# A change to a kernel

A Trainium2 kernel in raw Bass. Each change is traced through the code before it is run; then its result is given, and at the end why.

## The inputs

From the reference program:

~~~python
D_MODEL = 1024
BATCH = 1
SEQ = 512
DEPTH = 2
HEAD_DIM = 64
N_GROUP_HEADS = 4
GROUP_WIDTH = N_GROUP_HEADS * HEAD_DIM
N_MIXERS = 4
MIX_WIDTH = N_MIXERS * GROUP_WIDTH
ROPE_THETA = 500000.0
ROPE_FRACTION = 4
RMS_EPS = 1e-6
MOBA_BLOCK = 256
MOBA_TOPK = 3
MOBA_Q_CHUNK = 16
RWKV_DECAY_LORA = 64
RWKV_A_LORA = 64
RWKV_GATE_LORA = 128
RWKV_LN_EPS = 64e-5
RWKV_SPLITS = [GROUP_WIDTH, RWKV_DECAY_LORA, GROUP_WIDTH, GROUP_WIDTH, RWKV_A_LORA, RWKV_GATE_LORA]
RWKV_WIDTH = sum(RWKV_SPLITS)
SGU_CHUNK = 128
DIFF_QK_DIM = HEAD_DIM // 2
DIFF_Q_BLOCK = 128
DIFF_SUBLN_EPS = 1e-5
A_COLS = 3 * GROUP_WIDTH
B_COLS = RWKV_WIDTH
C_COLS = 2 * GROUP_WIDTH
D_COLS = 3 * GROUP_WIDTH
IN_WIDTH = A_COLS + B_COLS + C_COLS + D_COLS
N_EXPERT_GROUPS = 4
EXPERTS_PER_GROUP = 8
N_EXPERTS = N_EXPERT_GROUPS * EXPERTS_PER_GROUP
EXPERT_TOPK = 2
EXPERT_FF = D_MODEL // 2
MOE_ROW_BLOCK = 128
kernel_name = 'hybrid_moba_rwkv7_sgu_diffattn_hmoe'
~~~

The reference program's inputs, by name, type and shape:

~~~text
x: float32 [1, 512, 1024]
norm1_g: float32 [2, 1024]
w_in: float32 [2, 1024, 3072]
rwkv_mu: float32 [2, 1024]
rwkv_w0: float32 [2, 256]
rwkv_w2: float32 [2, 64, 256]
rwkv_a0: float32 [2, 256]
rwkv_a2: float32 [2, 64, 256]
rwkv_g2: float32 [2, 128, 256]
rwkv_kk: float32 [2, 256]
rwkv_ka: float32 [2, 256]
rwkv_rk: float32 [2, 4, 64]
rwkv_ln_g: float32 [2, 256]
rwkv_ln_b: float32 [2, 256]
sgu_ln_g: float32 [2, 256]
sgu_ln_b: float32 [2, 256]
sgu_w: float32 [2, 4, 128, 128]
sgu_b: float32 [2, 4, 128]
diff_lq1: float32 [2, 32]
diff_lk1: float32 [2, 32]
diff_lq2: float32 [2, 32]
diff_lk2: float32 [2, 32]
diff_subln_g: float32 [2, 64]
w_out: float32 [2, 1024, 1024]
norm2_g: float32 [2, 1024]
router_group_w: float32 [2, 1024, 4]
router_group_b: float32 [2, 4]
router_expert_w: float32 [2, 1024, 32]
router_expert_b: float32 [2, 32]
moe_w_gate: float32 [2, 32, 1024, 512]
moe_w_up: float32 [2, 32, 1024, 512]
moe_w_down: float32 [2, 32, 512, 1024]
final_g: float32 [1024]
~~~

## The kernel

This version passes the check below. Parts that the changes do not touch are left out, as marked.

~~~python
import math
from contextlib import ExitStack
import concourse.bass as bass
from concourse import mybir
import numpy as np
F32 = mybir.dt.float32
I32 = mybir.dt.int32
U8 = mybir.dt.uint8
ALU = mybir.AluOpType
ACT = mybir.ActivationFunctionType
AX = mybir.AxisListType
P = 128
SEQ, D, DEPTH = 512, 1024, 2
NT = SEQ // P
KD = D // P
HEADS, HD, GW = 4, 64, 256
NE, GROUPS, EPG, FF = 32, 4, 8, 512
KF = FF // P
CAP = 64
NOV = (2 * SEQ - NE) // CAP
ROWS = (NE + NOV) * CAP
ZB_N = 4
ZEROING = -(-(NE + NOV) // ZB_N) + -(-NOV // ZB_N)
NR = GROUPS + NE
BN = 512
NEG = -1.0e30
RMS_EPS, SUBLN_EPS, LN_EPS, RWKV_LN_EPS = 1e-6, 1e-5, 1e-5, 64e-5
LOG_DECAY = -math.exp(-0.5)
WARM = 24
UNITS_PER_STEP = [1] * 10 + [1, 0] * 3 + [0, 1] * 8 + [0] * 3
PAIRS = 2 * (SEQ // P)
LEVELS = [1, 2, 4, 8, 16, 32, 64]
def layout(fields):
    at, out = 0, {}
    for name, n in fields:
        out[name] = (at, n)
        at += n
    return out, at
CF, NCF = layout([("ident", P), ("zeros", 3 * P), ("causal", P), ("unit", 4 * P), ("head", P), ("ones", P),
                  ("cosA", NT * 8), ("sinA", NT * 8), ("cosD", NT * 4), ("sinD", NT * 4),
                  ("down4", GROUPS), ("down8", EPG), ("slot0", NE), ("hop", NE), ("blocks", NOV)])
PC, NPC = layout([("g1", KD), ("mu", 8), ("w0", 2), ("a0", 2), ("kk", 2), ("ka", 2), ("rk", 2),
                  ("lng", 2), ("lnb", 2), ("sgub", HEADS), ("g2", KD)])
PR, NPR = layout([("sgug", GW), ("sgub", GW), ("subln", HD), ("lq1", 32), ("lk1", 32), ("lq2", 32),
                  ("lk2", 32), ("lam", 1), ("oml", 1), ("rb", NR)])
def build(nc, x, w_in, w_out, pcol, prow, w2a2, g2, sguT, router, norm2_g, w_gate, w_up, w_down,
          final_g, cf, cm, out):
    ctx, of_layer = ExitStack(), ExitStack()
    with ctx:
        def sb(name, n, dt=F32):
            return ctx.enter_context(nc.sbuf_tensor(name, [P, n], dt))
        def view(t, lo, n, pat=None, **kw):
            v = t[:, lo:lo + n]
            return v.rearrange(pat, **kw) if pat else v
        sems = []
        def sem(name):
            sems.append(of_layer.enter_context(nc.semaphore(name)))
            return sems[-1]
        X = sb("X", NT * D)
        XNTb = sb("XNT", KD * SEQ)
        RING = sb("RING", 6 * 4096)
        TOK = sb("TOK", 4 * 2048)
        XSb = sb("XS", 8 * SEQ)
        SC = sb("SCAN", 4096)
# ... lines 65 to 68 left out
        OMU = sb("OMU", 8)
        OKA = sb("OKA", 2)
        RT = sb("ROUTER", KD * NR)
        SM = sb("SMALL", 300)
        IDX = sb("IDX", 8, I32)
        WT = sb("WT", 8)
        OVI = sb("OVI", NOV + 1, I32)
        PSALL = ctx.enter_context(nc.psum_tensor("banks", [P, 8 * BN], F32))
        PS = [PSALL[:, i * BN:(i + 1) * BN] for i in range(8)]
        def cst(name):
            lo, n = CF[name]
            return CFs[:, lo:lo + n]
        def pc(name, i):
            return PCs[:, PC[name][0] + i:PC[name][0] + i + 1]
        def pr(name):
            lo, n = PR[name]
            return PRs[:, lo:lo + n]
        X3 = X[:, :].rearrange("p (i d) -> p i d", i=NT)
        XNT = XNTb[:, :].rearrange("p (k t) -> p k t", k=KD)
        QKT = view(XNTb, 0, 2048, "p (j t) -> p j t", j=4)
        PB = view(XNTb, 2048, 2048, "p (b m t) -> p b m t", b=2, m=2)
        MT = view(XNTb, 0, 1024, "p (j t) -> p j t", j=2)
        SLOT = [RING[:, s * 4096:(s + 1) * 4096] for s in range(6)]
        SC0 = 3 * 4096
        XN = view(RING, SC0, 4096, "p (i d) -> p i d", i=NT)
        WORK = [view(RING, SC0 + 516 * i, 516) for i in range(7)]
        UB = view(RING, SC0, 4096, "p (u n) -> p u n", u=8)
        DB = view(RING, SC0 + 4096, 1024, "p (u n) -> p u n", u=8)
        EB = view(RING, SC0 + 5120, 1024, "p (u n) -> p u n", u=8)
        MB = view(RING, SC0 + 6144, 1024, "p (u n) -> p u n", u=8)
        FIN = [view(RING, SC0 + 6144 + 512 * i, 512) for i in range(2)]
        TT = view(RING, SC0 + 7168, 1536, "p (w m n) -> p w m n", w=3, m=4)
        ZB = view(RING, SC0 + 8704, 128)
        SA = view(RING, SC0 + 8832, 128)
        ST = view(RING, SC0 + 8960, 128)
        PT = view(RING, SC0 + 9088, 1024, "p (b t) -> p b t", b=2)
        Y = view(RING, SC0 + 10112, 1024, "p (c t) -> p c t", c=2)
        W2A2 = view(RING, SC0 + 11136, 256)
        G2 = view(RING, SC0 + 11392, 256)
        SGT = view(RING, SC0 + 11648, 512, "p (h t) -> p h t", h=HEADS)
        TK = [view(TOK, b * 2048, 2048, "p (i n) -> p i n", i=NT) for b in range(4)]
        QKV = {"A": TK[0], "D": TK[2]}
        BLOCK_TO = [TK[0], TK[1], TK[3], TK[2]]
        VAD, UV = TK[1], TK[3]
        OT = view(TOK, 0, 2048, "p (j t) -> p j t", j=4)
        PB2 = view(TOK, 2 * 2048, 2048, "p (b m t) -> p b m t", b=2, m=2)
        SUBSQ, SUBRS = TK[3][:, 0:2, GW:], TK[3][:, 2:4, GW:]
        zeros_then_causal = CFs[:, CF["zeros"][0]:CF["zeros"][0] + SEQ]
        def pbuf(m, n, h, a):
            if m == "A":
                return PB[:, n % 2, h, :]
            return (PB, PB2)[n % 2][:, h, a, :]
        XS = XSb[:, :].rearrange("p (g t) -> p g t", g=8)
        AR = view(SC, 0, 2048, "p (c m w t) -> p c m w t", c=2, m=4, w=2)
        BT = view(SC, 2048, 1024, "p (c t) -> p c t", c=2)
        KT = view(SC, 3072, 1024, "p (c t) -> p c t", c=2)
# ... lines 125 to 127 left out
        XR, ZT = view(TOK, 0, 1024), view(TOK, 4096, 1024)
        XT = view(TOK, 6144, KD * P, "p (k s) -> p k s", k=KD)
        HS = view(XSb, 0, 256)
        HID = view(XSb, 256, 256)
        HT = view(XSb, 512, 256, "p (j s) -> p j s", j=2)
        YS = [view(XSb, 1280 + b * 512, 512) for b in range(2)]
        YG = [view(TOK, n * 1024, 1024) for n in range(8)]
        RW = view(XSb, 3328, 768)
        PICKS = view(XSb, 1024, (NT + 2) * NE)
        small_at = [0]
        def small(n):
            lo = small_at[0]
            small_at[0] += n
            assert small_at[0] <= 300
            return SM[:, lo:lo + n]
# ... lines 143 to 148 left out
        xslots = nc.dram_tensor("x_slots", (ROWS, D), F32).ap()
        yslots = nc.dram_tensor("y_slots", (ROWS, D), F32).ap()
        xs_e = xslots.rearrange("(e s) d -> e s d", s=CAP)
        ys_e = yslots.rearrange("(e s) d -> e s d", s=CAP)
        def y_rows(e):
            return ys_e[bass.ds(e, 1)].rearrange("a s (n d) -> (a n) s d", n=2)
# ... lines 155 to 158 left out
        const_in = ctx.enter_context(nc.semaphore("const_in"))
        x_in = ctx.enter_context(nc.semaphore("x_in"))
        first_norm = ctx.enter_context(nc.semaphore("first_norm"))
        slots_zeroed = ctx.enter_context(nc.semaphore("slots_zeroed"))
        zero_tile = ctx.enter_context(nc.semaphore("zero_tile"))
        masks_made = ctx.enter_context(nc.semaphore("masks_made"))
        scattered = ctx.enter_context(nc.semaphore("scattered"))
        y2_stored = [ctx.enter_context(nc.semaphore(f"y2_stored{h}")) for h in range(2)]
        gathered = [ctx.enter_context(nc.semaphore(f"gathered{n}")) for n in range(8)]
        with nc.Block() as block:
            @block.sync
            def _(sp):
                sp.dma_start(X3, x.rearrange("b (i p) d -> p (b i) d", p=P)).then_inc(x_in, 16)
                sp.dma_start(CFs[:, :], cf).then_inc(const_in, 16)
                sp.dma_start(SLOT[5][:, 0:14 * P], cm).then_inc(const_in, 16)
                sp.wait_ge(const_in, 32)
            @block.vector
            def _(dve):
                dve.wait_ge(const_in, 32)
                nc.vector.tensor_copy(CMs[:, :], SLOT[5][:, 0:14 * P]).then_inc(masks_made, 1)
                dve.wait_ge(first_norm, 4)
                nc.vector.tensor_scalar(rs1, ss1, 1.0 / D, RMS_EPS, ALU.mult, ALU.add).then_inc(first_norm, 1)
                dve.wait_ge(first_norm, 6)
                nc.vector.reciprocal(rs1, rs1).then_inc(first_norm, 1)
            @block.scalar
            def _(act):
                act.wait_ge(x_in, 16)
                for i in range(NT):
                    nc.scalar.activation(XNTb[:, i * D:(i + 1) * D], X3[:, i, :], ACT.Square,
                                         accum_out=ss1[:, i:i + 1]).then_inc(first_norm, 1)
                act.wait_ge(first_norm, 5)
                nc.scalar.activation(rs1, rs1, ACT.Sqrt).then_inc(first_norm, 1)
            @block.gpsimd
            def _(pool):
                nc.gpsimd.memset(ZT, 0.0).then_inc(zero_tile, 1)
# ... lines 194 to 229 left out
        PROJ = ([("b", g) for g in range(8)] + [("t", (0, 0))] + [("l", n) for n in range(6)]
                + [("n", c) for c in range(2)] + [("t", (0, i)) for i in range(1, NT)]
                + [("t", (b, i)) for b in range(1, 4) for i in range(NT)])
        LATE = PROJ.index(("t", (1, 1)))
# ... lines 234 to 252 left out
        def run_mixers(**do):
            for kind, args in mixer_steps():
                if kind in do:
                    do[kind](*args)
        def copied(*group):
            return PROJ.index(group) - 7
        BLOCK_USED = [4, 8] + [PROJ.index(("t", (b, NT - 1))) + 1 for b in range(4)]
        def mixed(k):
            if k in (2, 3):
                return Y[:, k - 2, :]
            if k in (4, 5):
                return MT[:, k - 4, :]
            return OT[:, k if k < 2 else k - 4, :]
        with nc.Fori(0, DEPTH) as layer:
            with nc.Block() as block:
# ... lines 268 to 286 left out
                    def load(e, h, waits):
                        for m, v in enumerate((wg_v, wu_v, wd_v)):
                            s = (2 + 3 * h + m) % 6
                            sp.wait_ge(*waits[m])
                            src = v[bass.ds(layer * NE + e, 1)]
                            if m < 2:
                                sp.dma_start(SLOT[s], src.rearrange("a p n -> p (a n)")).then_inc(slot_full[s], 16)
                            else:
                                sp.dma_start(SLOT[s].rearrange("p (k d) -> p k d", k=KF),
                                             src.rearrange("a p k d -> p (a k) d")).then_inc(slot_full[s], 16)
# ... lines 297 to 299 left out
                    def load_rows(c):
                        sp.dma_start(XR, xs_2[bass.ds(c, 1)].rearrange("a s d -> s (a d)")).then_inc(rows_full, 16)
                    sp.wait_ge(rows_sent, 1)
                    load_rows(0)
                    with sp.Fori(1, NE // 2) as i:
                        sp.wait_ge(xt_ps, i)
                        load_rows(i)
                        for h in range(2):
                            e = 2 * i + h
                            load(e, h, [(gate_ps, e - 1), (up_ps, e - 1), (y2_ps, e - 1)])
                    sp.wait_ge(routed, 3)
                    nov = sp.value_load(OVI[0:1, NOV:NOV + 1], min_val=0, max_val=NOV)
                    sp.wait_ge(xt_ps, NE // 2)
                    sp.wait_ge(y2_ps, NE - 1)
                    sp.sem_inc(ov_free, 1)
                    with sp.If(nov > 0):
                        with sp.Fori(0, nov) as j:
                            e = sp.value_load(OVI[0:1, bass.ds(j, 1)], min_val=0, max_val=NE - 1)
                            w = layer * NE + e
                            sp.wait_ge(ov_free, j + 1)
                            sp.dma_start(XR[0:CAP, :], xs_e[bass.ds(j + NE, 1)].rearrange("a s d -> s (a d)")).then_inc(ov_rows, 16)
                            sp.dma_start(SLOT[2], wg_v[bass.ds(w, 1)].rearrange("a p n -> p (a n)")).then_inc(ov_in, 16)
                            sp.dma_start(SLOT[3], wu_v[bass.ds(w, 1)].rearrange("a p n -> p (a n)")).then_inc(ov_in, 16)
                            sp.dma_start(SLOT[4].rearrange("p (k d) -> p k d", k=KF),
                                         wd_v[bass.ds(w, 1)].rearrange("a p k d -> p (a k) d")).then_inc(ov_in, 16)
                            sp.wait_ge(ov_out, j + 1)
                            sp.dma_start(y_rows(j + NE), YS[0]).then_inc(ov_st, 16)
                            sp.wait_ge(ov_st, 16 * (j + 1))
                            sp.sem_inc(ov_free, 1)
                    sp.sem_inc(ov_end, 1)
                @block.tensor
                def _(pe):
                    mm, tr = nc.tensor.matmul, nc.tensor.transpose
                    ident = cst("ident")
                    for i in range(NT):
                        pe.wait_ge(n1_scaled, i + 1)
                        for k in range(KD):
                            last = tr(PS[k][:, i * P:(i + 1) * P], XN[:, i, k * P:(k + 1) * P], ident)
                            if i == NT - 1:
                                last.then_inc(n1_turned, 1)
                    def project(g):
                        kind, a = PROJ[g]
                        bank = PS[bank_of[g]]
                        before = [q for q in range(g) if bank_of[q] == bank_of[g]]
                        if before:
                            if before[-1] < 8:
                                pe.wait_ge(xs_mixed, before[-1] + 1)
                            else:
                                pe.wait_ge(proj_copied, before[-1] - 7)
                        if kind == "b":
                            n, j = g // 4, g % 4
                            if j == 0:
                                pe.wait_ge(slot_full[n], 16)
                            w = SLOT[n].rearrange("p (k n) -> p k n", k=KD)
                            for k in range(KD):
                                if g == 0:
                                    pe.wait_ge((n1_copied_a, n1_copied_v)[k % 2], k // 2 + 1)
                                last = mm(bank[:, :], w[:, k, j * P:(j + 1) * P], XNT[:, k, :], start=(k == 0), stop=(k == KD - 1))
                            last.then_inc(proj_ps, 1)
                        elif kind == "t":
                            b, i = a
                            n = b + 2
                            if i == 0:
                                pe.wait_ge(slot_full[n % 3], 16 * (n // 3 + 1))
                            w = SLOT[n % 3].rearrange("p (k n) -> p k n", k=KD)
                            for k in range(KD):
                                last = mm(bank[:, :], XNT[:, k, i * P:(i + 1) * P], w[:, k, :], start=(k == 0), stop=(k == KD - 1))
                            last.then_inc(proj_ps, 1)
                        elif kind == "n":
                            pe.wait_ge(kk_sq, a + 1)
                            mm(bank[:, :], cst("head"), WORK[5 + a][:, 0:SEQ], start=True, stop=True).then_inc(proj_ps, 1)
                        else:
                            w, c = divmod(a, 2)
                            cols = slice(c * P, (c + 1) * P)
                            if a == 0:
                                pe.wait_ge(params_in, 80)
                                pe.wait_ge(lora_in, 1)
                                pe.wait_ge(xs_mixed, 8)
                            if w == 0:
                                last = mm(bank[:, :], W2A2[0:64, cols], XS[0:64, 0, :], start=True, stop=True)
                            elif w == 1:
                                last = mm(bank[:, :], W2A2[64:128, cols], XS[64:128, 0, :], start=True, stop=True)
                            else:
                                pe.wait_ge(lora_in, 2)
                                last = mm(bank[:, :], G2[:, cols], XS[:, 5, :], start=True, stop=True)
                            last.then_inc(proj_ps, 1)
                    for g in range(LATE):
                        project(g)
                    def mix_positions():
                        pe.wait_ge(sgu_v, 1)
                        pe.wait_ge(sgu_w, 1)
                        for i in range(NT):
                            for h in range(HEADS):
                                last = mm(PS[6 + i // 2][:, (i % 2) * GW + h * HD:(i % 2) * GW + (h + 1) * HD],
                                          SGT[:, h, :], UV[:, i, GW + h * HD:GW + (h + 1) * HD], start=True, stop=True)
                        last.then_inc(sgu_ps, 1)
                    def rwkv(c, m, step):
                        s = mix[m]
                        head = lambda t, j: t[j * HD:(j + 1) * HD]
                        v = lambda ch, j: TT[:, 2, ch, j * HD:(j + 1) * HD]
                        hc = lambda j: slice(j * HD, (j + 1) * HD)
                        if step[0] == "P":
                            pe.wait_ge(scan_in, c + 1)
                            if c == 0:
                                pe.wait_ge(proj_copied, LATE - 8)
                            if c:
                                pe.wait_ge(mix["A"]["fin_in"], 4)
                            for u in range(2 * step[1], 2 * step[1] + 2):
                                ch, j = divmod(u, 2)
                                if u >= 2:
                                    pe.wait_ge(s["prod_masked"], u - 1)
                                bank, t = PS[1 + u % 2], slice(ch * P, (ch + 1) * P)
                                ar = head(AR[:, c, ch, :, :], j).rearrange("p w t -> p (w t)")
                                mm(bank[:, 0:256], head(BT[:, c, t], j), ar, start=True, stop=True)
                                mm(bank[:, 256:512], head(KT[:, c, t], j), ar, start=True, stop=True).then_inc(s["prod_ps"], 1)
                            for j in range(2 if step[1] == 3 else 0):
                                for ch in range(4):
                                    last = mm(PS[3 + j][:, ch * P:(ch + 1) * P], head(AR[:, c, ch, 0, :], j),
                                              head(BT[:, c, ch * P:(ch + 1) * P], j), start=True, stop=True)
                                last.then_inc(s["prod_ps"], 1)
                        elif step == "T":
                            pe.wait_ge(s["prod_masked"], 10)
                            for w, src in enumerate((BT[:, c, :], KT[:, c, :], XS[:, 3 + c, :])):
                                for ch in range(4):
                                    last = tr(PS[1 + w][:, ch * P:(ch + 1) * P], src[:, ch * P:(ch + 1) * P], ident)
                                last.then_inc(s["turn_ps"], 1)
                        elif step[0] == "L":
                            n = step[1]
                            for q in range(2):
                                if n == 1:
                                    pe.wait_ge(s["turned"], 3)
                                    pe.wait_ge(s["eye"], 6)
                                else:
                                    pe.wait_ge(s["de_merged"], 4 * (n - 2) + 2 * q + 2)
                                for w in range(4):
                                    u = 4 * q + w
                                    last = mm(PS[1 + q][:, w * P:(w + 1) * P], UB[:, u, 0:P], DB[:, u, :], start=True, stop=True)
                                last.then_inc(s["m1_ps"], 1)
                            for q in range(2):
                                pe.wait_ge(s["m1_copied"], 2 * (n - 1) + q + 1)
                                for side in range(2):
                                    if n == 6 and side == 0:
                                        continue
                                    if n == 6:
                                        pe.wait_ge(s["de_merged"], 20 + q)
                                    elif n > 1 or q > 0:
                                        pe.wait_ge(s["de_merged"], 4 * (n - 1) + 2 * q + side - 1)
                                    for w in range(4):
                                        u = 4 * q + w
                                        if side == 0:
                                            last = mm(PS[3][:, w * P:(w + 1) * P], EB[:, u, :], MB[:, u, :], start=True, stop=True)
                                        else:
                                            last = mm(PS[4][:, w * P:(w + 1) * P], MB[:, u, :], EB[:, u, :], start=True, stop=True)
                                    last.then_inc(s["de_ps"], 1)
                        elif step[0] == "Z":
                            ch = step[1]
                            if ch == 0:
                                pe.wait_ge(s["de_merged"], 22)
                            else:
                                pe.wait_ge(s["s_done"], ch)
                            for j in range(2):
                                last = mm(PS[1][:, hc(j)], UB[:, 2 * ch + j, 256:384], v(ch, j), start=(j == 0), stop=(ch == 0 and j == 1))
                            if ch:
                                last = mm(PS[1][:, 0:P], AR[:, c, ch, 0, :], ST, start=False, stop=True)
                            last.then_inc(s["z_ps"], 1)
                        elif step[0] == "B":
                            ch = step[1]
                            pe.wait_ge(s["z_copied"], ch + 1)
                            for j in range(2):
                                last = mm(PS[2][:, hc(j)], EB[:, 2 * ch + j, :], ZB[:, hc(j)], start=True, stop=True)
                            last.then_inc(s["sa_ps"], 1)
                        elif step[0] == "S":
                            ch = step[1]
                            pe.wait_ge(s["sa_copied"], ch + 1)
                            if ch < 3:
                                mm(PS[4][:, 0:P], TT[:, 0, ch, :], SA, start=True, stop=False)
                                last = mm(PS[4][:, 0:P], TT[:, 1, ch, :], TT[:, 2, ch, :], start=False, stop=True)
                                last.then_inc(s["s_ps"], 1)
                            if ch:
                                pe.wait_ge(s["y_copied"], ch)
                            for j in range(2):
                                u, o = 2 * ch + j, PS[3][j * HD:(j + 1) * HD, 0:P]
                                mm(o, SA[:, hc(j)], UB[:, u, 128:256], start=True, stop=False)
                                last = mm(o, v(ch, j), UB[:, u, 384:512], start=False, stop=(ch == 0))
                            if ch:
                                last = mm(PS[3][:, 0:P], ST, AR[:, c, ch, 1, :], start=False, stop=True)
                            last.then_inc(s["y_ps"], 1)
                        elif step == "F":
                            pe.wait_ge(s["y_copied"], 4)
                            mm(PS[1][:, :], cst("head"), Y[:, c, :], start=True, stop=True).then_inc(s["fin_ps"], 1)
                            pe.wait_ge(s["fin_in"], 1)
                            mm(PS[2][:, :], cst("head"), FIN[0], start=True, stop=True).then_inc(s["fin_ps"], 1)
                            pe.wait_ge(s["fin_sq"], 1)
                            mm(PS[3][:, :], cst("head"), FIN[1], start=True, stop=True).then_inc(s["fin_ps"], 1)
                    def attn(m, u):
                        s, nm = mix[m], 2 if m == "D" else 1
                        if u == 0:
                            pe.wait_ge(roped[m], 2)
                            pe.wait_ge(sgu_done, 1)
                            pe.wait_ge(proj_copied, len(PROJ) - 8)
                            for j in range(4):
                                if j >= 2:
                                    pe.wait_ge(s["qk_copied"], j - 1)
                                for i in range(NT):
                                    last = tr(PS[5 + j % 2][:, i * P:(i + 1) * P], QKV[m][:, i, j * P:(j + 1) * P], ident)
                                last.then_inc(s["qk_ps"], 1)
                            pe.wait_ge(s["qk_copied"], 4)
                        if 2 <= u < PAIRS + 2:
                            n = u - 2
                            hp, i = divmod(n, NT)
                            pe.wait_ge(s["pt_copied"], 2 * n + 2)
                            if n == NT:
                                pe.wait_ge(s["o_done"], 1)
                            elif n == 0 and m == "D":
                                pe.wait_ge(mix["A"]["o_done"], 2)
                            for b in range(i + 1):
                                for h in range(2):
                                    v0 = (0 if m == "A" else GW) + (2 * hp + h) * HD
                                    last = mm(PS[0][h * HD:(h + 1) * HD, i * P:(i + 1) * P], VAD[:, b, v0:v0 + HD],
                                              PT[:, h, b * P:(b + 1) * P], start=(b == 0), stop=(b == i))
                            last.then_inc(s["o_ps"], 1)
                        def turn_probs(n, h):
                            pe.wait_ge(s["probs"], 2 * n + h + 1)
                            if n or h:
                                pe.wait_ge(s["pt_copied"], 2 * n + h)
                            elif m == "D":
                                pe.wait_ge(mix["A"]["pt_copied"], 2 * PAIRS)
                            for b in range(n % NT + 1):
                                last = tr(PS[7][:, b * P:(b + 1) * P], pbuf(m, n, h, nm - 1)[:, b * P:(b + 1) * P], ident)
                            last.then_inc(s["pt_ps"], 1)
                        def scores(n, a):
                            hp, i = divmod(n, NT)
                            w = (i + 1) * P
                            if n or a:
                                pe.wait_ge(s["maxed"], 2 * (nm * n + a))
                            for h in range(2):
                                rows = slice(h * 64 + a * 32, h * 64 + a * 32 + 64 // nm)
                                mm(PS[5 + h][:, 0:w], QKT[rows, hp, i * P:w], QKT[rows, 2 + hp, 0:w],
                                   start=True, stop=True).then_inc(s["scores"], 1)
                        if 1 <= u <= PAIRS:
                            turn_probs(u - 1, 0)
                        if u < PAIRS:
                            scores(u, 0)
                        if 1 <= u <= PAIRS:
                            turn_probs(u - 1, 1)
                        if u < PAIRS and m == "D":
                            scores(u, 1)
                        if m == "D" and u in (PAIRS, PAIRS + 1):
                            j = u - PAIRS
                            pe.wait_ge(sub_sq, j + 1)
                            pe.wait_ge(s["maxed"], 4 * PAIRS)
                            mm(PS[5 + j].rearrange("p (a n) -> p a n", a=2), cst("head"), SUBSQ, start=True, stop=True).then_inc(sub_ps, 1)
                        if m == "D" and u == PAIRS + 2:
                            pe.wait_ge(s["pt_copied"], 2 * PAIRS)
                            pe.wait_ge(s["o_done"], 2)
                            for t in range(2):
                                for i in range(NT):
                                    last = tr(PS[(7, 0)[t]][:, i * P:(i + 1) * P], UV[:, i, t * P:(t + 1) * P], ident)
                                last.then_inc(mt_ps, 1)
                    run_mixers(proj=project, rwkv=rwkv, attn=attn, sgu_out=mix_positions)
                    def turn_x(i):
                        pe.wait_ge(res_added, 5 + i)
                        if i >= 2:
                            pe.wait_ge(n2_copied_a, i - 1)
                            pe.wait_ge(n2_copied_v, i - 1)
                        for k in range(KD):
                            last = tr(PS[2 * (i % 2) + k // 4][:, (k % 4) * P:(k % 4 + 1) * P], X3[:, i, k * P:(k + 1) * P], ident)
                        last.then_inc(n2_turned, 1)
                    def route_logits(i):
                        rw = RT[:, :].rearrange("p (k n) -> p k n", k=KD)
                        pe.wait_ge(n2_copied_a, i + 1)
                        pe.wait_ge(n2_copied_v, i + 1)
                        pe.wait_ge(rt_scaled, 1)
                        for k in range(KD):
                            last = mm(PS[4][:, i * NR:(i + 1) * NR], X2T[:, i, k, :], rw[:, k, :], start=(k == 0), stop=(k == KD - 1))
                        last.then_inc(logits, 1)
                    for n, ks in ((0, (0, 1, 4, 5)), (0, (2, 3, 6, 7)), (1, range(KD))):
                        if n == 0 and ks[0] == 0:
                            pe.wait_ge(mt_a, 2)
                            pe.wait_ge(mix["D"]["fin_in"], 4)
                        elif n == 0:
                            pe.wait_ge(mix["D"]["y_done"], 1)
                            pe.wait_ge(sub_done, 2)
# ... lines 583 to 598 left out
                    for b in range(NT):
                        lo = b + 1 if b else 0
                        mm(PS[2][:, lo * NE:(NT + 1) * NE], cst("ones"), PICKS[:, (lo - b) * NE:(NT + 1 - b) * NE], start=(b == 0), stop=False)
                    mm(PS[2][:, 0:(NT + 1) * NE], before_me, PICKS[:, NE:], start=False, stop=True).then_inc(ranks, 1)
                    for n in range(WARM):
                        mm(PS[5][:, :], ident, XNT[:, n % KD, :], start=True, stop=True)
                    def turn_rows(n, done):
                        rows = XR[0:n, :].rearrange("s (p k) -> s p k", k=KD)
                        for k in range(KD):
                            last = tr(PS[k // 4][:, (k % 4) * P:(k % 4) * P + n], rows[:, :, k], ident[0:n, 0:n])
                        last.then_inc(done, 1)
                    def gate_or_up(w, bank, h):
                        w = w.rearrange("p (k n) -> p k n", k=KD)
                        for k in range(KD):
                            for f in range(2):
                                last = mm(bank[f * CAP:(f + 1) * CAP, 0:256], XT[:, k, h * CAP:(h + 1) * CAP], w[:, k, f * 256:(f + 1) * 256],
                                          start=(k == 0), stop=(k == KD - 1))
                        return last
                    def turn_hidden(done):
                        for j in range(2):
                            last = tr(PS[4][:, j * P:(j + 1) * P], HID[:, j * P:(j + 1) * P], ident)
                        last.then_inc(done, 1)
                    def down(w):
                        w = w.rearrange("p (k d) -> p k d", k=KF)
                        for k in range(KF):
                            f, j = divmod(k, 2)
                            for n in range(2):
                                last = mm(PS[5][n * CAP:(n + 1) * CAP, :], HT[:, j, f * CAP:(f + 1) * CAP], w[:, k, n * BN:(n + 1) * BN],
                                          start=(k == 0), stop=(k == KF - 1))
                        return last
                    full0 = (3, 3, 2, 0, 0, 0)
                    def weights(m, i, h):
                        slot = (2 + 3 * h + m) % 6
                        pe.wait_ge(slot_full[slot], 16 * (i + full0[slot] + 1))
                        return SLOT[slot]
# ... lines 634 to 654 left out
                    expert(NE // 2 - 1, 0)
                    expert(NE // 2 - 1, 1, last=True)
                    nov = pe.value_load(OVI[0:1, NOV:NOV + 1], min_val=0, max_val=NOV)
                    with pe.If(nov > 0):
# ... lines 659 to 676 left out
                    def root(t):
                        roots[0] += 1
                        act.wait_ge(root_in, roots[0])
                        ac(t, t, ACT.Sqrt).then_inc(root_out, 1)
# ... lines 681 to 722 left out
                    def decays(c):
                        act.wait_ge(cs_ready, c + 1)
                        if c:
                            act.wait_ge(scan_in, 1)
                        ac(WORK[4], WORK[0], ACT.Exp).then_inc(exps_ready, 1)
                        ac(WORK[2], WORK[0], ACT.Exp, scale=-1.0).then_inc(exps_ready, 1)
# ... lines 729 to 734 left out
                    def gelus():
                        act.wait_ge(lam_in, 1)
                        ac(lamt[:, 0:2], lamt[:, 0:2], ACT.Exp).then_inc(lam_in, 1)
                        act.wait_ge(proj_copied, copied("t", (2, NT - 1)))
                        for t in range(2):
                            ac(UV[:, 2 * t:2 * t + 2, :], UV[:, 2 * t:2 * t + 2, :], ACT.Gelu).then_inc(gelu_done, 1)
                        root(srs)
                    def rwkv(c, m, step):
                        s = mix[m]
                        if step == "T":
                            for w in range(3):
                                act.wait_ge(s["turn_ps"], w + 1)
                                ac(TT[:, w, :, :].rearrange("p m n -> p (m n)"), PS[1 + w][:, :], ACT.Copy).then_inc(s["turned"], 1)
                        elif step[0] == "L":
                            for q in range(2):
                                act.wait_ge(s["m1_ps"], 2 * (step[1] - 1) + q + 1)
                                if step[1] == 1 and c:
                                    act.wait_ge(mix["A"]["y_done"], 1)
                                if step[1] > 1:
                                    act.wait_ge(s["de_ps"], 4 * (step[1] - 2) + 2 * q + 2)
                                ac(MB[:, 4 * q:4 * q + 4, :].rearrange("p u n -> p (u n)"), PS[1 + q][:, :], ACT.Copy).then_inc(s["m1_copied"], 1)
                        elif step[0] == "Z":
                            ch = step[1]
                            act.wait_ge(s["z_ps"], ch + 1)
                            ac(ZB, PS[1][:, 0:P], ACT.Copy).then_inc(s["z_copied"], 1)
                        elif step[0] == "S":
                            ch = step[1]
                            act.wait_ge(s["y_ps"], ch + 1)
                            act.wait_ge(roped["A"], 2)
                            ac(Y[:, c, ch * P:(ch + 1) * P], PS[3][:, 0:P], ACT.Copy).then_inc(s["y_copied"], 1)
                        elif step == "F":
                            act.wait_ge(s["fin_in"], 2)
                            ac(FIN[1], Y[:, c, :], ACT.Square).then_inc(s["fin_sq"], 1)
                            root(FIN[1])
# ... lines 769 to 809 left out
                    def copy_x(i):
                        act.wait_ge(n2_turned, i + 1)
                        ac(X2T[:, i, 0:4, :].rearrange("p k t -> p (k t)"), PS[2 * (i % 2)][:, :], ACT.Copy).then_inc(n2_copied_a, 1)
# ... lines 813 to 838 left out
                def _(dve):
                    V = nc.vector
                    count, roots = [0], [0]
                    def link(ins):
                        count[0] += 1
                        ins.then_inc(vec, 1)
                        dve.wait_ge(vec, count[0])
                    def root(out, ss, scale, eps):
                        V.tensor_scalar(out, ss, scale, eps, ALU.mult, ALU.add).then_inc(root_in, 1)
                        roots[0] += 1
                        dve.wait_ge(root_out, roots[0])
                    def rstd(out, ss, scale, eps):
                        root(out, ss, scale, eps)
                        link(V.reciprocal(out, out))
# ... lines 853 to 863 left out
                    on_diag = ST.rearrange("p (a n) -> p a n", a=2)
                    link(V.tensor_tensor(on_diag, cst("ident").rearrange("p (a n) -> p a n", a=2),
                                         pr("subln")[:, None, :].to_broadcast([P, 2, HD]), ALU.mult))
                    link(V.tensor_reduce(slno, ST, AX.X, ALU.add))
# ... lines 868 to 922 left out
                    def gate_u():
                        dve.wait_ge(sgu_ps, 1)
                        for h in range(HEADS):
                            for t in range(2):
                                ps = PS[6 + t][:, :].rearrange("p (i n) -> p i n", i=2)[:, :, h * HD:(h + 1) * HD]
                                u = UV[:, 2 * t:2 * t + 2, h * HD:(h + 1) * HD]
                                link(V.scalar_tensor_tensor(u, ps, pc("sgub", h), u, ALU.add, ALU.mult))
                        dve.sem_inc(sgu_done, 1)
# ... lines 931 to 944 left out
                    def rwkv(c, m, step):
                        s = mix[m]
                        mask = lambda n, up: CMs[:, (7 * up + n) * P:(7 * up + n + 1) * P][:, None, :].to_broadcast([P, 4, P])
                        if step[0] == "P":
                            for u in range(2 * step[1], 2 * step[1] + 2):
                                dve.wait_ge(s["prod_ps"], u + 1)
                                V.tensor_tensor(UB[:, u, :], PS[1 + u % 2][:, :], cst("unit"), ALU.mult).then_inc(s["prod_masked"], 1)
                            if c:
                                for part in ((0,), (1,), (2,), (3, 4))[step[1]]:
                                    finish(0, "A", part)
                            if step[1] < 3:
                                return
                            dve.wait_ge(s["eye"], 2)
                            for j in range(2):
                                dve.wait_ge(s["prod_ps"], 9 + j)
                                V.copy_predicated(DB[:, j::2, :], mask(0, 0), PS[3 + j][:, :].rearrange("p (u n) -> p u n", u=4)).then_inc(s["prod_masked"], 1)
                            dve.wait_ge(s["prod_masked"], 10)
                            for q in range(2):
                                V.copy_predicated(EB[:, 4 * q:4 * q + 4, :], mask(0, 1), UB[:, 4 * q:4 * q + 4, 0:P]).then_inc(s["eye"], 2)
                        elif step[0] == "L":
                            n = step[1]
                            for q in range(2):
                                for side in range(2):
                                    if n == 6 and side == 0:
                                        continue
                                    done = 4 * (n - 1) + 2 * q + side + 1 if n < 6 else 21 + q
                                    dve.wait_ge(s["de_ps"], done)
                                    dst = (DB, EB)[side][:, 4 * q:4 * q + 4, :]
                                    V.copy_predicated(dst, mask(n, side), PS[3 + side][:, :].rearrange("p (u n) -> p u n", u=4)).then_inc(s["de_merged"], 1)
                        elif step[0] == "B":
                            ch = step[1]
                            dve.wait_ge(s["sa_ps"], ch + 1)
                            V.tensor_copy(SA, PS[2][:, 0:P]).then_inc(s["sa_copied"], 1)
                        elif step[0] == "S":
                            ch = step[1]
                            if ch < 3:
                                dve.wait_ge(s["s_ps"], ch + 1)
                                cc = carry[:, 4 * c + ch:4 * c + ch + 1]
                                dve.wait_ge(s["y_ps"], ch + 1)
                                t = PS[4][:, 0:P]
                                if ch:
                                    link(V.tensor_tensor(ST, t, ST, ALU.add))
                                    t = ST
                                V.scalar_tensor_tensor(ST, t, cc, cst("head"), ALU.mult, ALU.mult).then_inc(s["s_done"], 1)
                        elif step == "F":
                            y, r, k, v = Y[:, c, :], XS[:, 6 + c, :], XS[:, 1 + c, :], XS[:, 3 + c, :]
                            dve.wait_ge(s["de_ps"], 22)
                            dve.wait_ge(s["y_ps"], 4)
                            link(V.tensor_tensor(FIN[0], r, k, ALU.mult))
                            V.tensor_scalar(FIN[0], FIN[0], pc("rk", c), None, ALU.mult).then_inc(s["fin_in"], 1)
                            dve.wait_ge(s["fin_ps"], 1)
                            V.scalar_tensor_tensor(y, PS[1][:, :], -1.0 / HD, y, ALU.mult, ALU.add).then_inc(s["fin_in"], 1)
                            dve.wait_ge(s["fin_ps"], 2)
                            V.tensor_tensor(FIN[0], PS[2][:, :], v, ALU.mult).then_inc(s["fin_in"], 1)
                            dve.wait_ge(s["fin_ps"], 3)
                            root(FIN[1], PS[3][:, :], 1.0 / HD, RWKV_LN_EPS)
                            dve.sem_inc(s["fin_in"], 1)
                        elif step == "G":
                            for part in range(5):
                                finish(c, m, part)
                    def attn(m, u):
# ... lines 1006 to 1023 left out
                        if u < PAIRS:
# ... lines 1025 to 1029 left out
                            for a in range(nm):
                                for h in range(2):
                                    n = 2 * (nm * u + a) + h
                                    dve.wait_ge(s["scores"], n + 1)
                                    V.tensor_tensor_reduce(pbuf(m, u, h, a)[:, 0:w], PS[5 + h][:, 0:w], zeros_then_causal[:, SEQ - w:],
                                                           -1.0, -NEG, ALU.add, ALU.min, nmx[:, base + n:base + n + 1]).then_inc(s["maxed"], 1)
                        if u in (NT + 1, PAIRS + 1):
# ... lines 1037 to 1049 left out
                    def copy_x(i):
                        dve.wait_ge(n2_turned, i + 1)
                        V.tensor_copy(X2T[:, i, 4:8, :].rearrange("p k t -> p (k t)"), PS[2 * (i % 2) + 1][:, :]).then_inc(n2_copied_v, 1)
                    def scale_x(i):
                        V.scalar_tensor_tensor(XN2[:, i, :], X3[:, i, :], rs2[:, i:i + 1], G2ROW, ALU.mult, ALU.mult).then_inc(n2_scaled, 1)
# ... lines 1055 to 1074 left out
                    L = rv(0, NT * NR).rearrange("p (i n) -> p i n", i=NT)
# ... lines 1076 to 1078 left out
                    def first_max(vals, n, down, top, hot):
                        t3 = top[:, :, None]
                        wide = [P, NT, n]
                        link(V.tensor_reduce(top, vals, AX.X, ALU.max))
                        link(V.tensor_tensor(hot, vals, t3.to_broadcast(wide), ALU.is_equal))
                        link(V.tensor_tensor(hot, hot, down[:, None, :].to_broadcast(wide), ALU.mult))
                        link(V.tensor_reduce(rv(760, 4), hot, AX.X, ALU.max))
                        link(V.tensor_tensor(hot, hot, rv(760, 4)[:, :, None].to_broadcast(wide), ALU.is_equal))
# ... lines 1087 to 1144 left out
                    def copy_rows(n, done):
                        V.tensor_copy(XT[:, :, 0:n], PSALL[:, 0:2 * BN].rearrange("p (k s) -> p k s", k=KD)[:, :, 0:n]).then_inc(done, 1)
                    def hide(done):
                        V.tensor_tensor(HID, HS, PS[3][:, 0:256], ALU.mult).then_inc(done, 1)
                    def copy_hidden(done):
                        V.tensor_copy(HT.rearrange("p j s -> p (j s)"), PS[4][:, 0:256]).then_inc(done, 1)
# ... lines 1151 to 1167 left out
                    for h in range(2):
                        expert(0, h, first=True)
                    with dve.Fori(1, NE // 2 - 1) as i:
                        for h in range(2):
                            expert(i, h)
                    expert(NE // 2 - 1, 0)
                    expert(NE // 2 - 1, 1, last=True)
                    nov = dve.value_load(OVI[0:1, NOV:NOV + 1], min_val=0, max_val=NOV)
                    with dve.If(nov > 0):
# ... lines 1177 to 1197 left out
                def _(pool):
                    G = nc.gpsimd
                    done = [0]
                    def link(ins):
                        done[0] += 1
                        ins.then_inc(gp, 1)
                        pool.wait_ge(gp, done[0])
                    def rope(m, scratch, heads, half):
                        t = QKV[m].rearrange("p i (g n) -> p i g n", g=heads)
                        a1, a2 = t[:, :, :, 0:half], t[:, :, :, half:2 * half]
                        shp = [P, NT, heads, half]
                        cos, sin = (cst(f + m).rearrange("p (i n) -> p i n", i=NT)[:, :, None, :].to_broadcast(shp) for f in ("cos", "sin"))
                        w = [view(RING, scratch + q * 256, 256, "p (i g n) -> p i g n", i=NT, g=heads) for q in range(4)]
                        G.tensor_tensor(w[0], a1, cos, ALU.mult)
                        G.tensor_tensor(w[1], a2, sin, ALU.mult)
                        G.tensor_tensor(w[2], a2, cos, ALU.mult)
                        link(G.tensor_tensor(w[3], a1, sin, ALU.mult))
                        G.tensor_tensor(a1, w[0], w[1], ALU.subtract).then_inc(roped[m], 1)
                        G.tensor_tensor(a2, w[2], w[3], ALU.add).then_inc(roped[m], 1)
                    pool.wait_ge(proj_copied, copied("t", (0, NT - 1)))
                    rope("A", SC0 + 10112, 8, 8)
                    eye = cst("ident")[:, None, :].to_broadcast([P, 8, P])
                    for buf in (DB, EB):
                        G.tensor_copy(buf, eye).then_inc(mix["A"]["eye"], 1)
# ... lines 1222 to 1252 left out
        fin_in, fin_done, fin_out = (ctx.enter_context(nc.semaphore(n)) for n in ("fin_g", "fin_done", "fin_out"))
        OUTB = view(TOK, 0, 4096, "p (i d) -> p i d", i=NT)
        with nc.Block() as block:
            @block.sync
            def _(sp):
                sp.dma_start(G2ROW, final_g.rearrange("(a n) -> a n", a=1).to_broadcast([P, D])).then_inc(fin_in, 16)
                for i in range(NT):
                    sp.wait_ge(fin_done, i + 1)
                    sp.dma_start(out[0, i * P:(i + 1) * P, :], OUTB[:, i, :]).then_inc(fin_out, 16)
                sp.wait_ge(fin_out, 16 * NT)
            @block.vector
            def _(dve):
                dve.wait_ge(fin_in, 16)
                for i in range(NT):
                    nc.vector.scalar_tensor_tensor(OUTB[:, i, :], X3[:, i, :], rs1[:, i:i + 1], G2ROW, ALU.mult, ALU.mult).then_inc(fin_done, 1)
def constants():
    t = np.arange(P)
    cf = np.zeros((P, NCF), np.float32)
    def put(name, a):
        lo, n = CF[name]
        cf[:, lo:lo + n] = a
    before, upto = t[:, None] < t[None, :], t[:, None] <= t[None, :]
    put("ident", np.eye(P))
    put("causal", np.where(t[None, :] <= t[:, None], 0.0, NEG))
    put("unit", np.concatenate([before, upto, before, upto], 1))
# ... lines 1278 to 1296 left out
def kernel(x, norm1_g, w_in, rwkv_mu, rwkv_w0, rwkv_w2, rwkv_a0, rwkv_a2, rwkv_g2, rwkv_kk, rwkv_ka, rwkv_rk,
# ... lines 1298 to 1302 left out
    L = DEPTH
# ... lines 1304 to 1312 left out
    def slots(w, cols):
        parts = [np.asarray(w)[:, :, c].reshape(L, KD, P, len(c)).transpose(0, 2, 1, 3).reshape(L, P, -1) for c in cols]
        return np.ascontiguousarray(np.stack(parts, 1))
    def per_channel(a, n):
        return np.asarray(a).reshape(L, n, P).transpose(0, 2, 1)
# ... lines 1318 to 1337 left out
    args = [nc.dram_tensor(f"in_{k}", a.shape, mybir.dt.from_np(a.dtype), kind="ExternalInput").ap() for k, a in arrays.items()]
    out = nc.dram_tensor("out_dram", (1, SEQ, D), F32, kind="ExternalOutput").ap()
# ... lines 1340 to 1343 left out
~~~

## The check

Each version is built for the chip and then run in the instruction-level simulator with its race detector on. The run must end, and the outputs must be finite and agree with the reference within bounds. A version can fail by a data race, a semaphore race, a deadlock, NaN or inf, wrong values, a read of memory that it has not written, or a refusal by the build. The simulator fills memory that was never written with NaN and refuses most reads of bytes that still belong to an earlier tile.

## Change 1, to the kernel above

~~~diff
--- before.py
+++ after.py
@@ -393,6 +393,8 @@
                                 last = mm(PS[6 + i // 2][:, (i % 2) * GW + h * HD:(i % 2) * GW + (h + 1) * HD],
                                           SGT[:, h, :], UV[:, i, GW + h * HD:GW + (h + 1) * HD], start=True, stop=True)
                         last.then_inc(sgu_ps, 1)
+                    def keep_busy(b):
+                        mm(PS[b][:, P:4 * P], ident, zeros_then_causal[:, 0:3 * P], start=True, stop=True)
                     def rwkv(c, m, step):
                         s = mix[m]
                         head = lambda t, j: t[j * HD:(j + 1) * HD]
@@ -462,12 +464,16 @@
                             if ch:
                                 last = mm(PS[1][:, 0:P], AR[:, c, ch, 0, :], ST, start=False, stop=True)
                             last.then_inc(s["z_ps"], 1)
+                            if c:
+                                keep_busy(2)
                         elif step[0] == "B":
                             ch = step[1]
                             pe.wait_ge(s["z_copied"], ch + 1)
                             for j in range(2):
                                 last = mm(PS[2][:, hc(j)], EB[:, 2 * ch + j, :], ZB[:, hc(j)], start=True, stop=True)
                             last.then_inc(s["sa_ps"], 1)
+                            if c:
+                                keep_busy(1)
                         elif step[0] == "S":
                             ch = step[1]
                             pe.wait_ge(s["sa_copied"], ch + 1)
@@ -484,6 +490,8 @@
                             if ch:
                                 last = mm(PS[3][:, 0:P], ST, AR[:, c, ch, 1, :], start=False, stop=True)
                             last.then_inc(s["y_ps"], 1)
+                            if c:
+                                keep_busy(2)
                         elif step == "F":
                             pe.wait_ge(s["y_copied"], 4)
                             mm(PS[1][:, :], cst("head"), Y[:, c, :], start=True, stop=True).then_inc(s["fin_ps"], 1)
~~~

### Trace

1. The diff, hunk by hunk.
 - Hunk 1 defines `keep_busy(b)` on the tensor queue. It is one matmul into `PS[b][:, P:4 * P]` (columns 128 to 511), stationary `ident`, moving `zeros_then_causal[:, 0:3 * P]`, start and stop both set, no semaphore.
 - Hunk 2: for c=1, `keep_busy(2)` after step Z's `z_ps` and `keep_busy(1)` after step B's `sa_ps`.
 - Hunk 3: for c=1, `keep_busy(2)` after step S's `y_ps`.

2. Operands. `ident` is 128 by 128. `zeros_then_causal` is `CFs` from "zeros", 512 wide, so the slice is [128, 384]. The output is 384 fp32 = 1536 bytes at byte offset 512, ending at byte 2048, inside one bank. Both inputs are fp32 in SBUF. `mm` and `ident` are bound at the top of the tensor function. `CFs` comes from the first block's DMA, and `sp.wait_ge(const_in, 32)` holds there before that block ends. The values are constants and the product is never consumed, so the unseen part of `constants` does not matter here.

3. Z, ch=0, c=1: may ScalarE or VectorE still be in bank 2? Earlier users for c=1 are:
 - P: VectorE masks from `PS[1 + u % 2]`, closed by T's wait `prod_masked` ≥ 10.
 - T: ScalarE copies `PS[1 + w]`, closed at L n=1 by `turned` ≥ 3.
 - L: ScalarE copies `PS[1 + q]`. At n=6, q=1 the tensor queue waits for `m1_copied` ≥ 2*5+2 = 12, the last copy.

 All three waits stand before Z on the same queue, so bank 2 is quiet.

4. Z, ch=1 and ch=3: the last reader of bank 2 is `V.tensor_copy(SA, PS[2][:, 0:P])` of ch-1. S(ch-1) waited for `sa_copied` ≥ ch, namely 1 and 3, and S(ch-1) precedes Z(ch): Z waits `s_done` ≥ ch, which needs the `s_ps` of S(ch-1). Meanwhile ScalarE copies ZB from bank 1, a different bank from the one being filled. Closed.

5. B: `keep_busy(1)` against the ZB copy. B first executes `pe.wait_ge(s["z_copied"], ch + 1)`, values 1, 2, 4 for ch=0, 1, 3. The ScalarE copy has therefore completed. VectorE may now read bank 2 for SA, while the filler is in bank 1. No shared bank.

6. S: `keep_busy(2)` against the SA copy. S starts with `pe.wait_ge(s["sa_copied"], ch + 1)`, so the bank 2 read has completed. After `y_ps`, ScalarE reads bank 3 and VectorE reads bank 4; neither is bank 2.

7. Could a filler still be running when a later reader enters its bank? The SA copy waits for `sa_ps`, raised by a B matmul that follows Z's filler. The next ZB copy waits for `z_ps` of ch+1, raised after B's filler. After ch=3, F's reads of banks 1 and 2 wait for `fin_ps`. The Trainium skill's PSUM page says MATMULs start and complete in program order, and that an increment attached to a matmul fires on its completion. Each increment therefore covers the earlier filler.

8. Does start=True spoil a partial sum? By the same page it clears bits over the whole bank and leaves other columns' data. In bank 1, Z's group spans hc(0), hc(1) and the `ST` matmul, with only the first setting start. B's filler comes after that group ended, and Z(ch+1) begins with its own start. In bank 2, each B matmul has start and stop. The running groups in banks 3 and 4 are not touched. Columns 0 to 127 of banks 1 and 2 keep their data; no printed live data sits in columns 128 to 511 then, and F writes whole banks afresh.

9. Other users interleaved with c=1. The printed attention uses banks 0, 5, 6, 7 and the position mixing 6 and 7. `bank_of` is not printed. However, `attn` at u=0 waits for all projection copies, and existing c=1 steps already rewrite banks 1 and 2. Finishing of c=0: P for c=1 waits `mix["A"]["fin_in"]` ≥ 4, placed after the `PS[3]` read. The left-out parts of `finish`, `attn` and `mixer_steps` stay unjudged.

10. Semaphores: the fillers neither wait nor increment, so all counts (`z_ps`, `sa_ps`, `y_ps` up to 4) stand and no cycle arises.

11. Weighing: no fault was found. The riskiest access is S's filler in bank 2 beside VectorE's SA copy; `pe.wait_ge(s["sa_copied"], ch + 1)` closes it. The forecast is a pass, with the small remaining doubt in the unprinted step order.

Verdict before the run: it passes the check (chance of passing: 94 in 100).

### Result

The version passed the check. It also gave the right result on a Trainium2 chip.

## Why change 1 passed

A near version failed with a data race:

~~~text
PsumBankConflict: PSUM bank conflict (core 0): DVE READ(banks) and the earlier PE WRITE(banks) both use PSUM bank 4, partitions 0-31, and nothing orders them: the earlier instruction is PE instruction #846 and engine DVE is only synchronized with PE instructions through #845.
Prior Instruction I-1455 :  PE Matmult out=[dt.float32@banks_set+2176:[[4096, 128], [1, 384]]] in=[dt.float32@CF_set+128:[[1595, 128], [1, 384]], dt.float32@CF_set:[[1595, 128], [1, 128]]] start_tensor_calc=True stop_tensor_calc=True tile_size=(128, 128) tile_position=(0, 0) 
[cut]
~~~

From that version to this one:

~~~diff
--- before.py
+++ after.py
@@ -394,6 +394,6 @@
                                           SGT[:, h, :], UV[:, i, GW + h * HD:GW + (h + 1) * HD], start=True, stop=True)
                         last.then_inc(sgu_ps, 1)
-                    def keep_busy():
-                        mm(PS[4][:, P:4 * P], ident, zeros_then_causal[:, 0:3 * P], start=True, stop=True)
+                    def keep_busy(b):
+                        mm(PS[b][:, P:4 * P], ident, zeros_then_causal[:, 0:3 * P], start=True, stop=True)
                     def rwkv(c, m, step):
                         s = mix[m]
@@ -466,5 +466,5 @@
                             last.then_inc(s["z_ps"], 1)
                             if c:
-                                keep_busy()
+                                keep_busy(2)
                         elif step[0] == "B":
                             ch = step[1]
@@ -474,5 +474,5 @@
                             last.then_inc(s["sa_ps"], 1)
                             if c:
-                                keep_busy()
+                                keep_busy(1)
                         elif step[0] == "S":
                             ch = step[1]
@@ -492,5 +492,5 @@
                             last.then_inc(s["y_ps"], 1)
                             if c:
-                                keep_busy()
+                                keep_busy(2)
                         elif step == "F":
                             pe.wait_ge(s["y_copied"], 4)
~~~

The likeliest place to break is the filler after step S. `last.then_inc(s["y_ps"], 1)` releases VectorE, which, for ch < 3, waits for `s_ps` and `y_ps` and then reads `t = PS[4][:, 0:P]`. The filler issued after that increment is covered by neither wait.

In the near version the filler wrote `PS[4][:, P:4 * P]`. The message names a DVE read against an earlier PE write in bank 4, with DVE synchronized only through PE #845 and the filler being #846. Output offset 2176 is 4 * 512 + 128. The message does not name the DVE instruction; the read in step S is likely. Disjoint columns do not help: the Trainium skill's PSUM page says collision goes by bank and quadrant.

Here the call is `keep_busy(2)`. The earlier VectorE read of bank 2, the SA copy, is closed by `pe.wait_ge(s["sa_copied"], ch + 1)` before the S matmuls. The next SA copy waits for a later `sa_ps`. By the skill pages, matmuls complete in program order and an attached increment fires on completion, so that `sa_ps` covers the filler. After ch=3, F's read of bank 2 waits for `fin_ps` 2.

The trace in hindsight. Step 6 decided it: after `y_ps`, "VectorE reads bank 4; neither is bank 2", the very bank the near version's message names. Step 7 supplies the other half, the later increments covering the filler. Recounted: `m1_copied` 12, `z_copied` 1, 2 and 4, `sa_copied` 1 and 3, and 1536 bytes ending at byte 2048 all agree with the code.

Step 9 rested on left-out lines: `bank_of`, the mixer step order, and parts of `finish` and `attn`. The simulator run found no conflict there; the given chip result was right as well. Neither run prints those lines.

To carry over. When an unsignalled matmul is added after a matmul whose increment releases another engine, check which PSUM bank that engine then reads: the increment does not cover the added write, and disjoint columns of the same bank still conflict.
